# A change to a kernel

A Trainium2 kernel in raw Bass. Each change is traced through the code before it is run; then its result is given, and at the end why.

## The inputs

From the reference program:

~~~python
D_MODEL = 1024
BATCH = 1
SEQ = 1024
DEPTH = 1
DEC_BATCH = 1
DEC_SEQ = 512
PAST_LEN = 128
MLA_HEADS = 4
MLA_NOPE = 128
MLA_ROPE = 64
MLA_VDIM = 128
MLA_Q_LORA = 256
MLA_KV_LORA = 128
MLA_WIDTH = MLA_HEADS * MLA_VDIM
MLA_SCALE = (MLA_NOPE + MLA_ROPE) ** -0.5
ROPE_BASE = 10000.0
Q_BLOCK = 128
POOL_WINDOWS = (2, 4, 8, 16)
POOL_GROUPS = len(POOL_WINDOWS)
POOL_WIDTH = D_MODEL // 4
POOL_GROUP_DIM = POOL_WIDTH // POOL_GROUPS
GLA_HEADS = 4
GLA_WIDTH = D_MODEL // 4
GLA_KEY = GLA_WIDTH // 2
GLA_DK = GLA_KEY // GLA_HEADS
GLA_DV = GLA_WIDTH // GLA_HEADS
GLA_GATE_RANK = 16
GLA_GATE_NORM = 16.0
GLA_CHUNK = 64
MIX_WIDTH = MLA_WIDTH + POOL_WIDTH + GLA_WIDTH
NORM_EPS = 1e-6
IN_SIZES = (MLA_Q_LORA, MLA_KV_LORA, MLA_ROPE, MLA_WIDTH,
            POOL_WIDTH, POOL_WIDTH,
            GLA_KEY, GLA_KEY, GLA_WIDTH, GLA_GATE_RANK, GLA_GATE_RANK, GLA_WIDTH)
IN_COLS = sum(IN_SIZES)
IN_SPLITS = tuple(int(v) for v in np.cumsum(IN_SIZES)[:-1])
def setup_inputs(seed: int = 0) -> dict:
    key = jax.random.key(seed)
    ks = jax.random.split(key, 20)
    f32 = jnp.float32
    def nrm(k, shape, fan_in):
        return jax.random.normal(k, shape, f32) * (fan_in ** -0.5)
    def gain(k, shape):
        return 1.0 + 0.02 * jax.random.normal(k, shape, f32)
    return {
        "x_prompt": jax.random.normal(ks[0], (BATCH, SEQ, D_MODEL), f32),
        "x_sample": jax.random.normal(ks[1], (DEC_BATCH, DEC_SEQ, D_MODEL), f32),
        "norm_g": gain(ks[2], (DEPTH, D_MODEL)),
        "w_in": nrm(ks[3], (DEPTH, D_MODEL, IN_COLS), D_MODEL),
        "q_norm_g": gain(ks[4], (DEPTH, MLA_Q_LORA)),
        "w_uq": nrm(ks[5], (DEPTH, MLA_Q_LORA, MLA_HEADS * (MLA_NOPE + MLA_ROPE)), MLA_Q_LORA),
        "kv_norm_g": gain(ks[6], (DEPTH, MLA_KV_LORA)),
        "w_ukv": nrm(ks[7], (DEPTH, MLA_KV_LORA, MLA_HEADS * (MLA_NOPE + MLA_VDIM)), MLA_KV_LORA),
        "w_pool": nrm(ks[8], (DEPTH, POOL_GROUPS, POOL_GROUP_DIM, POOL_GROUP_DIM), POOL_GROUP_DIM),
        "pool_scale": gain(ks[9], (DEPTH, POOL_WIDTH)),
        "gk_up_fwd": nrm(ks[10], (DEPTH, GLA_GATE_RANK, GLA_KEY), GLA_GATE_RANK),
        "gk_bias_fwd": 0.1 * jax.random.normal(ks[11], (DEPTH, GLA_KEY), f32),
        "gk_up_bwd": nrm(ks[12], (DEPTH, GLA_GATE_RANK, GLA_KEY), GLA_GATE_RANK),
        "gk_bias_bwd": 0.1 * jax.random.normal(ks[13], (DEPTH, GLA_KEY), f32),
        "gla_norm_g": gain(ks[14], (DEPTH, GLA_DV)),
        "w_out": nrm(ks[15], (DEPTH, MIX_WIDTH, D_MODEL), MIX_WIDTH),
        "final_norm_g": gain(ks[16], (D_MODEL,)),
    }
def setup_inputs(seed=0):
    import zlib
    import numpy as np
    out = dict(_drawn_inputs(seed))
    spreads = {}
    factors = {'norm_g': 4.099,
     'q_norm_g': 34.569,
     'kv_norm_g': 31.957,
     'pool_scale': 85.51,
     'gk_up_fwd': 2.953,
     'gk_bias_fwd': 34.724,
     'gk_up_bwd': 2.968,
     'gk_bias_bwd': 35.704,
     'gla_norm_g': 200.0,
     'final_norm_g': 23.486}
    for name, (base, spread) in spreads.items():
        noise = np.random.default_rng([zlib.crc32(name.encode()), seed]).standard_normal(out[name].shape)
        drawn = base * np.exp(spread * noise) if base else spread * noise
        out[name] = __import__('jax').numpy.asarray(drawn.astype(out[name].dtype))
    for name, factor in factors.items():
        out[name] = (out[name] * factor).astype(out[name].dtype)
    return out
~~~

## The kernel

This version passes the check below. Parts that the changes do not touch are left out, as marked.

~~~python
from contextlib import ExitStack
from dataclasses import dataclass
import concourse.bass as bass
from concourse import mybir
F32 = mybir.dt.float32
F32R = mybir.dt.float32r
ALU = mybir.AluOpType
ACT = mybir.ActivationFunctionType
AX_X = mybir.AxisListType.X
P = 128
D_MODEL = 1024
SEQS = ((0, 1024), (1024, 512))
NT = 1536
TILES = NT // P
KT = D_MODEL // P
BLK = 512
TB = NT // BLK
EPS = 1e-6
Z_LR, Z_K, Z_Q, Z_V, Z_U, Z_CQ, Z_CKV = 0, 1, 2, 3, 5, 7, 9
# ... lines 20 to 23 left out
CHUNK = 64
CHUNKS = NT // CHUNK
# ... lines 26 to 32 left out
H_BYTES = KT * NT * 4
# ... lines 34 to 37 left out
class Region:
    def __init__(self, nc, at, end=SBUF_BYTES):
        self.nc, self.at, self.end = nc, at, end
        self.base = -(-nc.sbuf_base // 64) * 64
    def __call__(self, name, shape, dtype=F32):
        size = 4
        for n in shape[1:]:
            size *= n
        at, self.at = self.at, self.at + -(-size // 32) * 32
        assert self.at <= self.end, (name, self.at, self.end)
        return self.nc.alloc_sbuf_tensor_at(name, shape, dtype, offset=self.base + at)
def product(nc, out, a_hi, a_lo, b_hi, b_lo, first=True, last=True):
    nc.tensor.matmul(out, a_hi, b_hi, start=first, stop=False)
    nc.tensor.matmul(out, a_hi, b_lo, start=False, stop=False)
    return nc.tensor.matmul(out, a_lo, b_hi, start=False, stop=last)
X_SLOTS = 4
# ... lines 54 to 58 left out
ORDER = (Z_LR, Z_U, Z_U + 1, Z_K, Z_V, Z_V + 1, Z_Q) + tuple(range(Z_FIRST_GATE, Z_FIRST_GATE + 6)) + \
    (Z_CKV + Z_GATES, Z_CQ + Z_GATES, Z_CQ + Z_GATES + 1, Z_FIRST_GATE + 6, Z_FIRST_GATE + 7)
GATES_AT = (7, 8, 9, 10, 11, 12, 16, 17)
CKV_AT, CQ_AT = 13, 14
# ... lines 63 to 68 stand in the diff
HALF_ROPE = ROPE // 2
MLA_SCALE = (NOPE + ROPE) ** -0.5
SPLITS = (32, 16, 8, 4, 2, 1)
LEVELS = len(SPLITS) + 1
DIAGONAL = len(SPLITS)
DK, DV = 32, 64
# ... lines 75 to 77 left out
UNIT = 2 * P
UNITS = NT // UNIT
UNIT_CHUNKS = UNIT // CHUNK
# ... lines 81 to 96 left out
def phase_front(nc, cx, block, dram, gates_dram, mix_dram, k_rope_dram, rope_dram, h_hi, h_lo, z, psum, ident, sums, keep):
    with ExitStack() as mem:
        sem = cx.semaphore
        sb = Region(nc, AFTER_Z + 2 * H_BYTES, SUMS_AT)
        w_first = sb("z_w_raw", [P, D_MODEL])
        w_hi = sb("z_w_hi", [P, 2, D_MODEL], F32R)
        w_lo = sb("z_w_lo", [P, 2, D_MODEL], F32R)
# ... lines 104 to 118 left out
        rstd = sb("n_rstd", [P, TILES])
# ... lines 120 to 136 left out
        x_in = norm("n_x_in", [P, X_SLOTS, D_MODEL])
        x_norm = norm("n_x_norm", [P, 2, D_MODEL])
        g_row = norm("n_g_row", [P, D_MODEL])
# ... lines 140 to 147 left out
        for slot in range(2):
            q_level.append(main(f"g_q_level{slot}", [P, len(SPLITS), UNIT]))
            k_level.append(main(f"g_k_level{slot}", [P, len(SPLITS), UNIT]))
        q_ends = main("g_q_ends", [P, 2, 2, UNIT])
# ... lines 152 to 160 left out
        k_swapped = Region(nc, Z_Q * NT * 4, (Z_Q + 1) * NT * 4)("p_k_swapped", [ROPE, NT])
        tables = Region(nc, SUMS_AT)
        cos, sin = tables("p_cos", [P, NT]), tables("p_sin", [P, NT])
        over_first = Region(nc, AFTER_Z + 2 * H_BYTES, AFTER_Z + 2 * H_BYTES + D_MODEL * 4)
# ... lines 165 to 171 left out
        w_hi_at = AFTER_Z + 2 * H_BYTES + D_MODEL * 4
        rope_at = [[w_hi_at, w_hi_at + BLK * 4, w_hi_at + 2 * D_MODEL * 4, w_hi_at + 2 * D_MODEL * 4 + BLK * 4],
                   [AFTER_Z + n * NT * 4 for n in range(4)], [AFTER_Z + H_BYTES + n * NT * 4 for n in range(4)]]
        rope_parts = [[Region(nc, at)(f"p_rope{tb}{n}", [P, BLK]) for n, at in enumerate(rope_at[tb])] for tb in range(TB)]
        rope_split = [[Region(nc, at)(f"p_rope_split{tb}{n}", [P, BLK], F32R) for n, at in enumerate(rope_at[tb])]
                      for tb in range(TB)]
# ... lines 178 to 183 stand in the diff
        values = z[:, Z_V:Z_V + 2, :]
        x_loaded = [sem(f"n_x_loaded{s}") for s in range(X_SLOTS)]
        g_loaded = sem("n_g_loaded")
# ... lines 187 to 191 left out
        half_normal = sem("n_half_normal")
        squares_done = sem("n_squares_done")
        eps_added = sem("n_eps_added")
        rstd_ready = sem("n_rstd_ready")
        norm_ready = sem("n_norm_ready")
        turned = sem("n_turned")
        hi_ready = sem("n_hi_ready")
        lo_ready = sem("n_lo_ready")
        w_loaded = [sem(f"z_w_loaded{s}") for s in range(2)]
        gate_stored = [sem(f"z_gate_stored{s}") for s in range(2)]
        w_hi_ready = sem("z_w_hi_ready")
        w_lo_ready = sem("z_w_lo_ready")
        z_done = sem("z_done")
        z_emptied = sem("z_emptied")
# ... lines 206 to 212 stand in the diff
        gate_mm = sem("z_gate_mm")
        biased = sem("z_biased")
        soft_step = sem("z_soft_step")
# ... lines 216 to 278 left out
        mixed = sem("g_mixed")
        EARLY_CONSTS, MASKS = 11, 1
        STEPS_IN_MASK = LEVELS - 1
# ... lines 282 to 288 stand in the diff
            ap = ap[:, u * UNIT_CHUNKS:(u + 1) * UNIT_CHUNKS, shift:shift + CHUNK]
            return ap.rearrange("p c (n a h) -> p c n a h", a=2, h=h)[:, :, :, half, :]
        def bound(ap, u, h):
# ... lines 292 to 299 left out
        def unit_tokens(u):
            return slice(u * UNIT, (u + 1) * UNIT)
# ... lines 302 to 304 left out
        def _(sp):
            def load_x(n):
                if n >= X_SLOTS:
                    sp.wait_ge(norm_ready, n - X_SLOTS + 1)
                sp.dma_start(x_in[:, n % X_SLOTS, :], dram["x"][n * P:(n + 1) * P, :]).then_inc(x_loaded[n % X_SLOTS], 16)
            def load_w(o):
                if o >= 2:
                    sp.wait_ge(w_lo_ready, 1 if o == 2 else o)
# ... lines 313 to 323 left out
            for n in range(X_SLOTS, TILES):
# ... lines 325 to 335 left out
                sp.dma_start(gate_up[at:at + 2 * GATE_RANK, :, :], dram["gate_up"]).then_inc(early_loaded, 16)
            for tb in range(TB):
# ... lines 338 to 347 stand in the diff
                load_w(o)
                if o == 6:
# ... lines 350 to 377 left out
            sp.wait_ge(w_lo_ready, Z_TILES)
# ... lines 379 to 381 left out
            for tb in range(TB):
                t = slice(tb * BLK, (tb + 1) * BLK)
                for n, (part, ready) in enumerate(((1, rope_hi), (3, rope_hi), (0, rope_lo), (2, rope_lo))):
                    sp.wait_ge(ready, 2 * tb + n % 2 + 1)
                    sp.dma_start(rope_dram[n, :, t],
                                 rope_split[tb][part][:, :].bitcast(F32)).then_inc(rope_stored[tb], 16)
        @block.scalar
        def _(act):
# ... lines 390 to 400 stand in the diff
                                         ACT.Copy).then_inc(hi_ready, 1)
            def split_hi(o):
# ... lines 403 to 405 left out
                nc.scalar.activation(w_hi[:, o % 2, :], raw_of(o)[:, :], ACT.Copy).then_inc(w_hi_ready, 1)
            def empty(i):
# ... lines 408 to 420 left out
                elif tile == Z_Q:
                    nc.scalar.activation(z[:, Z_Q, t], bank, ACT.Copy, scale=2.0 * GLA_Q_SCALE).then_inc(z_emptied, 1)
                elif CKV_AT <= o < CKV_AT + 3:
# ... lines 424 to 430 left out
                    else:
                        nc.scalar.activation(keep.cq_hi[:, o - CQ_AT, t], bank, ACT.Copy,
                                             scale=q_gain[:, o - CQ_AT:o - CQ_AT + 1])
# ... lines 434 to 437 left out
                    nc.scalar.activation((squares_first if b < 2 else stage)[:, b % 2, :], bank, ACT.Square,
                                         scale=P ** -0.5 if o == CKV_AT else (2 * P) ** -0.5).then_inc(z_emptied, 1)
# ... lines 440 to 479 left out
            def take_q_mean():
                act.wait_ge(sq_mm, SQUARES)
                nc.scalar.activation(rstd[:, :], psum[:, 7, 0:TILES], ACT.Copy).then_inc(prepared, 1)
# ... lines 483 to 490 left out
            def soften():
                act.wait_ge(biased, 2 * TB)
                act.wait_ge(w_lo_ready, 2)
                for d in range(2):
                    nc.scalar.activation(soft[d][:, :], log_gate[:, d, :], ACT.Abs).then_inc(soft_step, 1)
                for d in range(2):
                    act.wait_ge(soft_step, d + 1)
                    nc.scalar.activation(soft[d][:, :], soft[d][:, :], ACT.Exp, scale=-1.0).then_inc(soft_step, 1)
# ... lines 499 to 508 left out
            def decay_keys(n):
# ... lines 510 to 518 left out
                nc.scalar.activation(k_decayed[:, n % 2, :].rearrange("p (c t) -> p c t", t=CHUNK), source,
                                     ACT.Exp, scale=GATE_SCALE).then_inc(k_exp_done, 1)
# ... lines 521 to 537 left out
            def exponentials(u):
                s = u % 2
                for g in range(GROUPS):
# ... lines 541 to 544 left out
                    nc.scalar.activation(k_level[s][:, group(g), :], k_level[s][:, group(g), :], ACT.Exp, scale=GATE_SCALE)\
                      .then_inc(key_exp_done, 1)
            def end_exponentials(u):
                s, chunks = u % 2, slice(u * UNIT_CHUNKS, (u + 1) * UNIT_CHUNKS)
                act.wait_ge(ends_expo, u + 1)
                nc.scalar.activation(q_ends[:, s, 0, :].rearrange("p (c t) -> p c t", t=CHUNK), sums[FWD][:, chunks, 1:],
                                     ACT.Exp, scale=GATE_SCALE).then_inc(ends_exp_done, 1)
                nc.scalar.activation(q_ends[:, s, 1, :], q_ends[:, s, 1, :], ACT.Exp, scale=GATE_SCALE)\
# ... lines 553 to 558 left out
            def take_rows(t):
# ... lines 560 to 566 left out
                nc.scalar.activation(o_squares[:, :, :], o_rows[:, t % 2, :, :], ACT.Square, scale=DV ** -0.5).then_inc(o_squared, 1)
            def take_outputs(b):
                act.wait_ge(o_turned, 4 * b + 4)
                for a in range(2):
                    nc.scalar.activation(values[:, a, b * BLK:(b + 1) * BLK], psum[:, 6 + a, :], ACT.Copy, scale=gla_gain[:, 0:1])\
                      .then_inc(mixed, 1)
            act.dma_start(g_in[0:1, :], dram["norm_g"].rearrange("(a d) -> a d", a=1)).then_inc(g_loaded, 16)
            act.dma_start(ident[:, :], dram["ident"]).then_inc(ident_loaded, 16)
# ... lines 575 to 582 stand in the diff
            for n in range(2, TILES):
                take_hi(n)
                if n + 2 < TILES:
# ... lines 586 to 669 left out
        def _(pool):
            def invert_root(n):
                pool.wait_ge(squares_done, n + 1)
                nc.gpsimd.tensor_tensor(rstd[:, n:n + 1], mean_sq[:, n:n + 1], eps[:, :], ALU.add).then_inc(eps_added, 1)
                pool.wait_ge(eps_added, n + 1)
                nc.gpsimd.tensor_tensor(rstd[:, n:n + 1], rstd[:, n:n + 1], minus_half[:, :], ALU.pow)\
                  .then_inc(rstd_ready, 1)
            def split_lo(o):
                if o == 0:
                    pool.wait_ge(norm_ready, 2)
                pool.wait_ge(w_hi_ready, o + 1)
                nc.gpsimd.tensor_tensor(w_lo[:, o % 2, :], raw_of(o)[:, :], w_hi[:, o % 2, :].bitcast(F32),
                                        ALU.subtract).then_inc(w_lo_ready, 1)
# ... lines 683 to 687 left out
            def key_exponents(u):
# ... lines 689 to 694 left out
                for g in range(GROUPS):
                    for n in range(IN_GROUP * g, IN_GROUP * (g + 1)):
# ... lines 697 to 699 left out
                        ins = nc.gpsimd.tensor_tensor(to(k_level[u % 2], n, h, 1), part(sums[BWD], u, h, 1, 0),
                                                      bound(sums[BWD], u, h), ALU.subtract)
                    ins.then_inc(key_expo, 1)
            def weight_keys(u):
                for g in range(GROUPS):
                    pool.wait_ge(key_exp_done, GROUPS * u + g + 1)
                    nc.gpsimd.tensor_tensor(k_level[u % 2][:, group(g), :], k_level[u % 2][:, group(g), :],
                                            k[:, unit_tokens(u)].unsqueeze(1).broadcast_to([P, IN_GROUP, UNIT]),
                                            ALU.mult).then_inc(k_ready, 1)
# ... lines 709 to 715 left out
            for n in range(TILES):
                invert_root(n)
                if n == 1:
                    split_lo(0)
# ... lines 720 to 722 left out
            def lay_out_pool(u):
# ... lines 724 to 728 left out
                nc.gpsimd.memset(even[:, POOL_AT[1] - 2 * POOL_PAD:POOL_AT[1]], 0.0)
                nc.gpsimd.memset(even[:, PADDED - POOL_PAD:], 0.0)
                pool.wait_ge(z_emptied, TB * (u + 2))
# ... lines 732 to 738 stand in the diff
            pool.wait_ge(stack_step, 1)
# ... lines 740 to 745 stand in the diff
            split_lo(4)
            split_lo(5)
            weight_decayed(0)
            weight_decayed(1)
            split_lo(6)
# ... lines 751 to 755 left out
            split_lo(7)
            weight_keys(0)
            key_exponents(1)
            split_lo(8)
            weight_keys(1)
            for u in range(2, UNITS):
# ... lines 762 to 764 left out
                split_lo(u + 7)
# ... lines 766 to 777 left out
            split_lo(13)
            invert_rows(9)
            invert_rows(10)
            split_lo(14)
# ... lines 782 to 784 left out
            split_lo(15)
            invert_means(mean_sq, 0)
            split_lo(16)
            pool.wait_ge(prepared, CKV)
            subtract(keep.ckv_lo[:, :], ckv[:, :], keep.ckv_hi[:, :]).then_inc(ckv_lo_ready, 1)
            split_lo(17)
            pool.wait_ge(prepared, K_ROPE)
            subtract(keep.k_rope_lo[0:ROPE, :], k_swapped[:, :], keep.k_rope[0:ROPE, :]).then_inc(k_rope_lo, 1)
            invert_means(rstd, 1)
            pool.wait_ge(root_step, 4)
            nc.gpsimd.tensor_scalar(keep.q_scale[:, :], rstd[:, :], MLA_SCALE, None, ALU.mult).then_inc(root_step, 1)
# ... lines 796 to 798 left out
        def _(dve):
            def normalise(n):
                dve.wait_ge(rstd_ready, n + 1)
# ... lines 802 to 810 stand in the diff
            def add_bias(n):
                d, tb = n // TB, n % TB
                dve.wait_ge(gate_mm, n + 1)
                nc.vector.tensor_scalar(log_gate[:, d, tb * BLK:(tb + 1) * BLK], psum[:, 6 + n % 2, :],
                                        gate_bias[:, d:d + 1], None, ALU.add).then_inc(biased, 1)
            def add_up_gates(d):
# ... lines 817 to 825 left out
                nc.vector.tensor_tensor_scan(flat, scan_keep[:, :], flat, 0.0, ALU.mult, ALU.add).then_inc(log_step, 1)
# ... lines 827 to 833 left out
            steps = [0]
            def step(instruction):
                steps[0] += 1
                instruction.then_inc(pool_step, 1)
                dve.wait_ge(pool_step, steps[0])
# ... lines 839 to 870 left out
            def weight_queries(u):
                if u % 2 == 0:
                    dve.wait_ge(z_emptied, 6 * TB + u // 2 + 1)
                for g in range(GROUPS):
                    dve.wait_ge(q_exp_done, GROUPS * u + g + 1)
                    nc.vector.scalar_tensor_tensor(
                        out=q_level[u % 2][:, group(g), :], in0=q_level[u % 2][:, group(g), :], scalar=0.5,
                        in1=q[:, unit_tokens(u)].unsqueeze(1).broadcast_to([P, IN_GROUP, UNIT]),
                        op0=ALU.mult, op1=ALU.mult).then_inc(q_ready, 1)
# ... lines 880 to 888 left out
            def weight_ends(u):
                s = u % 2
                dve.wait_ge(ends_exp_done, 2 * u + 2)
                nc.vector.scalar_tensor_tensor(
                    out=q_ends[:, s, :, :], in0=q_ends[:, s, :, :], scalar=0.5,
                    in1=q[:, unit_tokens(u)].unsqueeze(1).broadcast_to([P, 2, UNIT]),
                    op0=ALU.mult, op1=ALU.mult).then_inc(ends_ready, 1)
            def scan_states(d):
# ... lines 897 to 900 left out
                done = CHUNKS * d
                last = [0, 0]
                for n in range(max(counts)):
                    for run, count in enumerate(counts):
# ... lines 905 to 912 left out
                        else:
                            dve.wait_ge(state_step, last[run])
# ... lines 915 to 918 left out
                        done += 1
                        last[run] = done
# ... lines 921 to 937 left out
            def scale_rows(t):
                rows = o_rows[:, t % 2, :, :]
                dve.wait_ge(o_inverted, t + 1)
                nc.vector.tensor_tensor(rows, rows, stats[:, t % 2, :].unsqueeze(2).broadcast_to([P, HEADS, DV]), ALU.mult)\
# ... lines 942 to 944 left out
            for half, done in enumerate((half_normal, norm_ready)):
                cols = slice(half * BLK, (half + 1) * BLK)
                dve.wait_ge(g_spread, half + 1)
                nc.vector.tensor_copy(g_row[:, cols], psum[:, half, :]).then_inc(g_copied, 1)
                dve.wait_ge(g_copied, half + 1)
# ... lines 950 to 958 stand in the diff
            nc.vector.tensor_tensor(w_lo[:, 1, :], raw_of(1)[:, :], w_hi[:, 1, :].bitcast(F32), ALU.subtract).then_inc(w_lo_ready, 1)
            normalise(3)
            for n in range(2, TILES):
                if 4 <= n + 1 < TILES:
                    normalise(n + 1)
                take_lo(n)
            dve.wait_ge(early_loaded, 16 * EARLY_CONSTS)
            def split_lr(tb):
                rows, t = slice(4 * GATE_RANK, 6 * GATE_RANK), slice(tb * BLK, (tb + 1) * BLK)
                dve.wait_ge(z_emptied, 2 * tb + 1)
                nc.vector.tensor_tensor(lr_rest[rows, t], z[rows, Z_LR, t], lr_stack[rows, t].bitcast(F32), ALU.subtract)\
# ... lines 970 to 1013 left out
            def normalise_kv():
                dve.wait_ge(turned_over, KV_ROWS_TURNED)
                nc.vector.scalar_tensor_tensor(out=ckv[:, :].rearrange("p (a t) -> p a t", a=TB),
                                               in0=ckv[:, :].rearrange("p (a t) -> p a t", a=TB), scalar=kv_gain[:, 0:1],
                                               in1=psum[:, 4:7, :], op0=ALU.mult, op1=ALU.mult).then_inc(ckv_ready, 1)
            def weight_k():
# ... lines 1020 to 1022 left out
                nc.vector.tensor_tensor(k_swapped[:, :], k_swapped[:, :], sin[0:ROPE, :], ALU.mult).then_inc(k_step, 1)
                nc.vector.tensor_tensor(k_raw[:, :], k_raw[:, :], cos[0:ROPE, :], ALU.mult).then_inc(k_step, 1)
# ... lines 1025 to 1035 left out
            def rotate(tb):
                t, parts = slice(tb * BLK, (tb + 1) * BLK), rope_parts[tb]
# ... lines 1038 to 1040 left out
                for part, (half, table) in zip(parts, ((one, cos), (two, sin), (two, cos), (one, sin))):
                    nc.vector.tensor_tensor(part[:, :], half, table[:, t], ALU.mult).then_inc(rope_step, 1)
                for n, op in enumerate((ALU.subtract, ALU.add)):
                    dve.wait_ge(rope_step, 4 * tb + 2 * n + 2)
                    nc.vector.tensor_tensor(parts[2 * n][:, :], parts[2 * n][:, :], parts[2 * n + 1][:, :], op).then_inc(rope_turned, 1)
            def split_rope(tb):
                parts, split = rope_parts[tb], rope_split[tb]
                for n in range(2):
                    dve.wait_ge(rope_hi, 2 * tb + n + 1)
                    nc.vector.tensor_tensor(split[2 * n][:, :], parts[2 * n][:, :], split[2 * n + 1][:, :].bitcast(F32),
# ... lines 1051 to 1066 left out
            rotate(2)
            split_rope(1)
            split_rope(2)
# ... lines 1070 to 1085 stand in the diff
                                                 ident[:, :])
                    mm.then_inc(turned, 1)
            def project(i, first, last):
                o, tb = EARLY_BLOCKS[i] if i < EARLY else (i // TB, i % TB)
                t = slice(tb * BLK, (tb + 1) * BLK)
                if first == 0:
                    pe.wait_ge(w_lo_ready, o + 1)
# ... lines 1093 to 1096 left out
                for k in range(first, last):
                    c = slice(k * P, (k + 1) * P)
                    mm = product(nc, psum[:, bank_of(i), :], w_hi[:, o % 2, c], w_lo[:, o % 2, c],
                                 h_hi[:, k, t], h_lo[:, k, t], k == 0, k == KT - 1)
                if last == KT:
                    mm.then_inc(z_done, 1)
            def make_gates(n):
# ... lines 1104 to 1110 stand in the diff
                nc.tensor.matmul(psum[:, 6 + n % 2, :], gate_stack[:, d, :], lr_stack[:, tb * BLK:(tb + 1) * BLK],
                                 start=True, stop=True).then_inc(gate_mm, 1)
            def turn_values(n):
# ... lines 1114 to 1117 left out
                for a in range(4):
                    t = (2 * n + a // 2) * P
                    mm = nc.tensor.transpose(psum[:, 4 + n % 2, a * P:(a + 1) * P], z[:, Z_V + a % 2, t:t + P], ident[:, :])
                mm.then_inc(v_mm, 1)
            def turn_keys(n):
# ... lines 1123 to 1127 left out
                for a in range(4):
                    mm = nc.tensor.transpose(psum[:, 6 + n % 2, a * P:(a + 1) * P], k_decayed[:, n % 2, a * P:(a + 1) * P],
                                             ident[:, :])
                mm.then_inc(k_mm, 1)
            def pool_heads(b):
# ... lines 1133 to 1137 left out
                for m in range(2):
                    mm = nc.tensor.matmul(psum[:, 2 + m, :], w_pool[:, m, :], z[:, Z_U + m, b * BLK:(b + 1) * BLK],
                                          start=True, stop=True)
                mm.then_inc(pool_mm, 1)
            def add_up(n):
# ... lines 1143 to 1150 left out
                for a in range(4):
                    t = 4 * tb + a
                    for head in range(HEADS):
                        cols = slice(DK * head, DK * (head + 1))
                        for half in range(2):
                            rows = slice(CHUNK * half, CHUNK * (half + 1))
                            at = (t % 8) * DV
                            mm = nc.tensor.matmul(psum[cols, 2 + 2 * (t // 8) + half, at:at + DV],
# ... lines 1159 to 1161 left out
                mm.then_inc(kv_mm, 1)
            def compare(t):
# ... lines 1164 to 1171 left out
                for n in range(LEVELS):
                    for head in range(HEADS):
                        rows = slice(DK * head, DK * (head + 1))
                        for half in range(2):
# ... lines 1176 to 1181 left out
                            mm = nc.tensor.matmul(psum[CHUNK * half:CHUNK * (half + 1), 2 + head, n * CHUNK:(n + 1) * CHUNK],
                                                  keys, moving, start=True, stop=True, skip_group_check=True)
                mm.then_inc(attn_mm, 1)
            def output(t):
# ... lines 1186 to 1205 left out
                for head in range(HEADS):
                    for half in range(2):
                        rows = slice(CHUNK * half, CHUNK * (half + 1))
                        mm = nc.tensor.matmul(row_out(head, half), attn[rows, t % 2, head, :],
                                              values[rows, head // 2, t * P + (head % 2) * DV:t * P + (head % 2 + 1) * DV],
                                              start=(head, half) in fresh, stop=True, skip_group_check=True)
                mm.then_inc(o_mm, 1)
            def turn_rows(t):
# ... lines 1214 to 1218 left out
                for a in range(2):
                    mm = nc.tensor.transpose(psum[:, 6 + a, (t % 4) * P:(t % 4 + 1) * P],
                                             o_rows[:, t % 2, 2 * a:2 * a + 2, :].rearrange("p h e -> p (h e)"), ident[:, :])
                mm.then_inc(o_turned, 1)
            def sum_latent_squares(b):
# ... lines 1224 to 1230 left out
                for a in range(4):
                    mm = nc.tensor.matmul(psum[:, bank, 4 * tb + a:4 * tb + a + 1], (squares_first if b < 2 else stage)[:, b % 2, a * P:(a + 1) * P],
                                          ones[:, :], start=(b in (0, TB) and a == 0), stop=(b in (TB - 1, SQUARES - 1) and a == 3),
                                          skip_group_check=True)
                mm.then_inc(sq_mm, 1)
            def make_w_q():
                pe.wait_ge(mla_weights_loaded, 48)
                for h in range(HEADS):
                    for n in range(2):
                        at = (2 * h + n) % 4 * P
                        mm = nc.tensor.matmul(psum[:, 4 + h // 2, at:at + P], w_uq_t[:, h, n, :], w_uk_t[:, h, :],
                                              start=True, stop=True)
                mm.then_inc(turned_over, 1)
            def turn_to_bank(source):
                for t in range(TILES):
                    mm = nc.tensor.transpose(psum[:, 4 + t // 4, (t % 4) * P:(t % 4 + 1) * P], source[:, t * P:(t + 1) * P],
                                             ident[:, :])
                return mm
            def rope_queries(tb):
# ... lines 1250 to 1258 left out
                for n in range(2):
                    for c in range(2):
                        mm = product(nc, psum[:, bank + n, :], w_rope_hi[:, n, c, :], w_rope_lo[:, n, c, :],
                                     keep.cq_hi[:, c, t], keep.cq_lo[:, c, t], c == 0, c == 1)
                mm.then_inc(rope_mm, 1)
# ... lines 1264 to 1277 left out
            def mixing(i, half):
# ... lines 1279 to 1309 left out
                    compare(p // 3)
                if p >= 2 and p % 3 == 2 and p // 3 < TILES + 2:
                    if p // 3 >= 2:
# ... lines 1313 to 1329 stand in the diff
                    nc.tensor.matmul(psum[:, 5, :], idle[:, 0:P], idle[:, :], start=True, stop=True)
            pe.wait_ge(idle_set, 2)
            keep_running(3)
            pe.wait_ge(g_loaded, 16)
            for half in range(2):
                nc.tensor.matmul(psum[:, half, :], g_ones[0:1, :], g_in[0:1, half * BLK:(half + 1) * BLK], start=True, stop=True)\
                  .then_inc(g_spread, 1)
            pe.wait_ge(ident_loaded, 16)
# ... lines 1338 to 1351 stand in the diff
                mixing(i, 0)
                prepare_attention(i, 0)
                if i == 20:
# ... lines 1355 to 1360 left out
                project(i, 4, KT)
        return FrontDone(z_emptied, gate_stored, mix_stored, pool_stored, rope_stored, rope_step, root_step, ckv_lo_ready,
                         k_rope_lo, k_padded, k_stacked, w_q_lo_ready, w_v_lo_ready)
STATE_AT = AFTER_Z + 2 * H_BYTES + D_MODEL * 4 + 4 * D_MODEL * 4 + 2 * BLK * 4
# ... lines 1365 to 1390 left out
class MlaKeep:
    def __init__(self, nc):
# ... lines 1393 to 1436 left out
        halves = [home(f"o_w_hi{n}", [P, BLK], F32R) for n, home in enumerate(homes)]
# ... lines 1438 to 1442 left out
PAIR = 2 * P
# ... lines 1444 to 1471 left out
def phase_mla_attend(nc, cx, block, front, rope_dram, gates_dram, mix_dram, w_out_dram, w_out_loaded, gate_loaded, mix_loaded, psum,
                     ident, keep):
    with ExitStack() as mem:
        sem = cx.semaphore
# ... lines 1476 to 1494 left out
        turned = sem("a_turned")
# ... lines 1496 to 1515 left out
        def _(sp):
# ... lines 1517 to 1529 left out
            for h in range(HEADS):
                for b in range(TB):
                    if (h, b) == (HEADS - 1, 1):
# ... lines 1533 to 1536 left out
                        sp.wait_ge(turned, QUERY_END[HEADS - 1, TB - 1])
# ... lines 1538 to 1543 left out
        def _(pool):
# ... lines 1545 to 1548 left out
            for k in range(KT):
# ... lines 1550 to 1553 left out
                if k == 7:
                    pool.wait_ge(gate_turned, 1)
                    nc.gpsimd.tensor_scalar(mix_gates, mix_gates, 1.0, 0.5, ALU.add, ALU.mult).then_inc(first_step, 1)
# ... lines 1557 to 1564 left out
                for half in range(2):
                    cols = slice(half * BLK, (half + 1) * BLK)
# ... lines 1567 to 1572 left out
            nc.gpsimd.tensor_scalar(heads_gates, heads_gates, 1.0, 0.5, ALU.add, ALU.mult).then_inc(first_step, 1)
# ... lines 1574 to 1576 left out
        def _(act):
            def turn_mix_gates():
                act.wait_ge(first_step, 1)
                gates = keep.gate_first[:, 4:KT, :]
                nc.scalar.activation(gates, gates, ACT.Tanh, scale=0.5).then_inc(gate_turned, 1)
            def turn_heads_gates():
                act.wait_ge(first_step, 4)
                gates = keep.gate_first[:, 0:4, :]
                nc.scalar.activation(gates, gates, ACT.Tanh, scale=0.5).then_inc(gate_opened, 1)
# ... lines 1586 to 1593 left out
            def project(h, b):
                act.wait_ge(turned, QUERY_END[h, b])
# ... lines 1596 to 1601 left out
            def exponentials(m):
# ... lines 1603 to 1605 left out
                if m >= SLOTS:
                    act.wait_ge(turned, TILE_END[m - SLOTS])
                nc.scalar.activation(weights[:, m % SLOTS, 0:count * P].rearrange("p (a k) -> p a k", k=BLK),
                                     psum[:, banks, :], ACT.Exp, bias=bias[:, m:m + 1],
                                     scale=keep.q_scale[:, tile:tile + 1], accum_out=total[:, m:m + 1])\
                  .then_inc(exp_done, 1)
            def take_turned(tile):
# ... lines 1613 to 1618 left out
                for n, item in turned_banks(tile):
                    act.wait_ge(turned, item)
# ... lines 1621 to 1646 left out
        def _(dve):
# ... lines 1648 to 1656 left out
            for m in range(STEPS + GATHER_LAG):
                if m < STEPS:
# ... lines 1659 to 1664 left out
                    nc.vector.tensor_scalar(bias[:, m:m + 1], top[:, m:m + 1], keep.q_scale[:, tile:tile + 1], -1.0,
                                            ALU.mult, ALU.mult).then_inc(bias_ready, 1)
                for p in pair_at(m, GATHER_LAG):
# ... lines 1668 to 1671 left out
                    nc.vector.tensor_tensor(keep.mixed[:, h, t:t + PAIR], psum[:, 6 + p % 2, :PAIR],
                                            share_row[:, p % 2, :], ALU.mult).then_inc(gathered, 1)
# ... lines 1674 to 1699 left out
        def _(pe):
            def project(h, b):
# ... lines 1702 to 1705 left out
                for k in range(2):
                    mm = product(nc, psum[:, 4 + item % 2, :], keep.w_q_hi[:, h, k, :], keep.w_q_lo[:, h, k, :],
                                 keep.cq_hi[:, k, t], keep.cq_lo[:, k, t], k == 0, k == 1)
                mm.then_inc(turned, 1)
            def scores(m):
# ... lines 1711 to 1718 left out
                for n in range(count // 4):
# ... lines 1720 to 1723 left out
                    mm = nc.tensor.matmul(out, q_rope[:, q], keep.k_rope_lo[:, k], start=False, stop=True)
                mm.then_inc(scores_done, 1)
            def turn(m):
                pe.wait_ge(exp_done, m + 1)
                for n, item in turned_banks(m):
                    pe.wait_ge(turned_lo_ready, item - 2)
                    for k in range(4):
                        mm = nc.tensor.transpose(psum[:, 4 + item % 2, k * P:(k + 1) * P],
                                                 weights[:, m % SLOTS, (4 * n + k) * P:(4 * n + k + 1) * P], ident[:, :])
                    mm.then_inc(turned, 1)
            def values(p):
# ... lines 1735 to 1738 left out
                for k in range(count):
                    mm = product(nc, psum[:, 6 + p % 2, :PAIR], keep.tokens_hi[:, first + k, :],
# ... lines 1741 to 1752 left out
            def multiply_first(n):
# ... lines 1754 to 1757 left out
                mm = product(nc, psum[:, 1 + 2 * half, :], keep.first_hi[:, k, :], keep.first_lo[:, k, :],
# ... lines 1759 to 1786 left out
def phase_output(nc, cx, block, attend, w_loaded, first_gate_loaded, first_mix_loaded, gates_dram, mix_dram, final_g_dram, x_dram, y_dram,
                 keep, psum):
    with ExitStack() as mem:
        sem = cx.semaphore
        mla_mixed, w_hi, w_lo = keep.mixed, keep.w_out_hi, keep.w_out_lo
        m_hi, m_lo = keep.heads_hi, keep.heads_lo
        over_k_rope = Region(nc, Z_AT + 2 * D_MODEL * 4, 2 * NT * 4)
        g_row = over_k_rope("o_g_row", [P, D_MODEL])
        over_turned = Region(nc, keep.turned_at, AFTER_Z + 2 * H_BYTES)
        x_in = over_turned("o_x_in", [P, 2, D_MODEL])
# ... lines 1797 to 1801 left out
        rstd = over_turned("o_rstd", [P, 2])
# ... lines 1803 to 1815 left out
        squares_done = sem("o_squares_done")
        eps_added = sem("o_eps_added")
        rstd_ready = sem("o_rstd_ready")
# ... lines 1819 to 1878 left out
        def _(act):
# ... lines 1880 to 1883 left out
            def take_hi(i, s, first):
                n = 2 * i + s
                if not first:
                    act.wait_ge(out_mm, 2 * n - 2)
                act.wait_ge(gated, 2 * n + 1)
                nc.scalar.activation(m_hi[:, s, 0:4, :], mla_mixed[:, :, rows_of(n)], ACT.Copy).then_inc(m_hi_ready, 1)
                act.wait_ge(gated, 2 * n + 2)
                nc.scalar.activation(m_hi[:, s, 4:8, :], mix[s][:, :, :], ACT.Copy).then_inc(m_hi_ready, 1)
# ... lines 1892 to 1921 left out
            for half, total in enumerate((mean_half[:, :], mean_sq[:, 1:2])):
                cols = slice(half * BLK, (half + 1) * BLK)
# ... lines 1924 to 1926 left out
            for half in range(2):
                cols = slice(half * BLK, (half + 1) * BLK)
# ... lines 1929 to 1934 left out
            def take_lo(i, s):
                n = 2 * i + s
                dve.wait_ge(m_hi_ready, 2 * n + 1)
                nc.vector.tensor_tensor(m_lo[:, s, 0:4, :], mla_mixed[:, :, rows_of(n)], m_hi[:, s, 0:4, :].bitcast(F32),
                                        ALU.subtract).then_inc(m_lo_ready, 1)
                dve.wait_ge(m_hi_ready, 2 * n + 2)
                nc.vector.tensor_tensor(m_lo[:, s, 4:8, :], mix[s][:, :, :], m_hi[:, s, 4:8, :].bitcast(F32),
                                        ALU.subtract).then_inc(m_lo_ready, 1)
# ... lines 1943 to 1952 left out
            def normalise(i, s):
                n = 2 * i + s
                dve.wait_ge(rstd_ready, n + 1)
                nc.vector.scalar_tensor_tensor(out=y[:, s, :], in0=y[:, s, :], scalar=rstd[:, s:s + 1],
                                               in1=g_row[:, :], op0=ALU.mult, op1=ALU.mult).then_inc(y_ready, 1)
# ... lines 1958 to 2007 left out
        psum = whole.enter_context(nc.psum_tensor("psum", [P, 8, BLK], F32))
# ... lines 2009 to 2015 left out
        h_hi = h_mem("h_hi", [P, KT, NT], F32R)
        h_lo = h_mem("h_lo", [P, KT, NT], F32R)
# ... lines 2018 to 2112 left out
~~~

## The check

Each version is built for the chip and then run in the instruction-level simulator with its race detector on. The run must end, and the outputs must be finite and agree with the reference within bounds. A version can fail by a data race, a semaphore race, a deadlock, NaN or inf, wrong values, a read of memory that it has not written, or a refusal by the build. The simulator fills memory that was never written with NaN and refuses most reads of bytes that still belong to an earlier tile. The race detector takes semaphore waits and drains, with what follows from them, as order. Queue order serves between TensorE's matmuls and transposes, except in the row-tile case below; on another engine it does not order a compute instruction's write after an earlier compute instruction's read, whatever the distance. It also counts as data races, when nothing orders them, two engines on one PSUM bank and 32-partition quadrant, reads included; two matmuls from different row tiles of one tiling mode into one bank and quadrant; and two Pool instructions in which different Q7 cores both read or both write the same 16 partitions, the cores being counted from each operand's start partition. A wait on an engine's compute instruction covers its earlier compute instructions. Most reads of SBUF or PSUM bytes last written under another tensor's name are refused, padding included.

## Change 1, to the kernel above

~~~diff
--- before.py
+++ after.py
@@ -63,6 +63,7 @@
 GATE_PLACE = (0, 1, 2, 3, 6, 7, 4, 5)
 BLOCKS = Z_TILES * TB
 EARLY = len(EARLY_BLOCKS)
+HIGH, H_LOW, W_LOW = range(3)
 def last_block_of(o):
     return {0: 4, 1: 5}.get(o, TB * o + TB - 1)
 NOPE, ROPE = 128, 64
@@ -178,6 +179,7 @@
         rope_parts_free = (TB * 17, TB * 17 + 1, TB * 17 + 1)
         q, k = z[:, Z_Q, :], z[:, Z_K, :]
         idle = Region(nc, Z_V * NT * 4, (Z_V + 1) * NT * 4)("z_idle", [P, BLK], F32R)
+        squares_out = Region(nc, Z_LR * NT * 4, Z_Q * NT * 4)("n_squares_out", [P, 2, D_MODEL])
         over_v = Region(nc, (Z_V + 1) * NT * 4, (Z_V + 2) * NT * 4)
         g_in, g_ones = over_v("n_g_in", [P, D_MODEL]), over_v("n_g_ones", [P, P])
         gate_stack = over_v("z_gate_stack", [P, 2, P], F32R)
@@ -206,7 +208,7 @@
         k_rope_stored = sem("z_k_rope_stored")
         stack_step = sem("z_stack_step")
         lr_lo_ready = sem("z_lr_lo_ready")
-        lr_stacked = sem("z_lr_stacked")
+        lr_stacked = [sem(f"z_lr_stacked{n}") for n in range(2)]
         early_loaded = sem("z_early_loaded")
         masks_loaded = sem("g_masks_loaded")
         keep_set = sem("z_keep_set")
@@ -282,7 +284,9 @@
         KEEP_STEPS = 2
         O_STEPS = 2
         def turned_bank(n, half):
-            return (2 if n == 1 else 6) + half
+            return {1: 2, 3: 2, 5: 4, 7: 4}.get(n, 6) + half
+        def early_place(n, half):
+            return 2 * half + n + 1 if n < 2 else 2 * n + half + 1
         def raw_of(o):
             return w_second if o == 1 else w_first
         def part(ap, u, h, half, shift):
@@ -338,10 +342,10 @@
                 t, rows = slice(tb * BLK, (tb + 1) * BLK), slice(4 * GATE_RANK, 6 * GATE_RANK)
                 sp.wait_ge(lr_lo_ready, tb + 1)
                 sp.dma_start(lr_stack[0:2 * GATE_RANK, t].bitcast(F32), lr_stack[rows, t].bitcast(F32))\
-                  .then_inc(lr_stacked, 16)
+                  .then_inc(lr_stacked[tb // 2], 16)
                 for at in (2 * GATE_RANK, 6 * GATE_RANK):
                     sp.dma_start(lr_stack[at:at + 2 * GATE_RANK, t].bitcast(F32), lr_rest[rows, t].bitcast(F32))\
-                      .then_inc(lr_stacked, 16)
+                      .then_inc(lr_stacked[tb // 2], 16)
             sp.wait_ge(z_emptied, 5)
             sp.dma_start(k_rope_dram[:, :], z[0:4 * GATE_RANK, Z_LR, :]).then_inc(k_rope_stored, 16)
             for o in range(3, Z_TILES):
@@ -390,11 +394,11 @@
             def square(n):
                 act.wait_ge(x_loaded[n % X_SLOTS], 16 * (n // X_SLOTS) + 16)
                 if n >= 2:
-                    act.wait_ge(turned, 2 * n - 2)
-                nc.scalar.activation(x_norm[:, n % 2, :], x_in[:, n % X_SLOTS, :], ACT.Square, scale=D_MODEL ** -0.5,
+                    act.wait_ge(squares_done, n - 1)
+                nc.scalar.activation(squares_out[:, n % 2, :], x_in[:, n % X_SLOTS, :], ACT.Square, scale=D_MODEL ** -0.5,
                                      accum_out=mean_sq[:, n:n + 1]).then_inc(squares_done, 1)
-            def take_hi(n):
-                for half in range(2):
+            def take_hi(n, halves=(0, 1)):
+                for half in halves:
                     act.wait_ge(turned, 2 * n + half + 1)
                     nc.scalar.activation(h_hi[:, 4 * half:4 * half + 4, n * P:(n + 1) * P],
                                          psum[:, turned_bank(n, half), :].rearrange("p (k t) -> p k t", k=4),
@@ -575,8 +579,9 @@
             square(0)
             square(1)
             split_hi(0)
-            take_hi(0)
-            take_hi(1)
+            for half in range(2):
+                take_hi(0, (half,))
+                take_hi(1, (half,))
             square(2)
             split_hi(1)
             square(3)
@@ -732,7 +737,6 @@
                 for (t0, n), at in zip(SEQS, POOL_AT):
                     ins = nc.gpsimd.tensor_copy(even[:, at:at + n], z[:, Z_U + u, t0:t0 + n])
                 ins.then_inc(pool_padded, 1)
-            split_lo(2)
             pool.wait_ge(early_loaded, 16 * EARLY_CONSTS)
             low = slice(4 * GATE_RANK, P)
             nc.gpsimd.tensor_copy(gate_stack[:, :, :], gate_up[:, :, :]).then_inc(stack_step, 1)
@@ -740,6 +744,7 @@
             nc.gpsimd.tensor_tensor(gate_stack[low, :, :], gate_up[low, :, :], gate_stack[low, :, :].bitcast(F32),
                                     ALU.subtract).then_inc(stack_step, 1)
             pool.wait_ge(stack_step, 2)
+            split_lo(2)
             split_lo(3)
             lay_out_pool(0)
             lay_out_pool(1)
@@ -802,9 +807,9 @@
                 nc.vector.scalar_tensor_tensor(out=x_norm[:, n % 2, :], in0=x_in[:, n % X_SLOTS, :],
                                                scalar=rstd[:, n:n + 1], in1=g_row[:, :],
                                                op0=ALU.mult, op1=ALU.mult).then_inc(norm_ready, 1)
-            def take_lo(n):
-                for half in range(2):
-                    dve.wait_ge(hi_ready, 2 * n + half + 1)
+            def take_lo(n, halves=(0, 1)):
+                for half in halves:
+                    dve.wait_ge(hi_ready, early_place(n, half))
                     at = (slice(None), slice(4 * half, 4 * half + 4), slice(n * P, (n + 1) * P))
                     nc.vector.tensor_tensor(h_lo[at], psum[:, turned_bank(n, half), :].rearrange("p (k t) -> p k t", k=4),
                                             h_hi[at].bitcast(F32), ALU.subtract).then_inc(lo_ready, 1)
@@ -950,9 +955,14 @@
                 dve.wait_ge(rstd_ready, 1)
                 nc.vector.scalar_tensor_tensor(out=x_norm[:, 0, cols], in0=x_in[:, 0, cols], scalar=rstd[:, 0:1],
                                                in1=g_row[:, cols], op0=ALU.mult, op1=ALU.mult).then_inc(done, 1)
-            normalise(1)
-            take_lo(0)
-            take_lo(1)
+            dve.wait_ge(rstd_ready, 2)
+            for half, done in enumerate((half_normal, norm_ready)):
+                cols = slice(half * BLK, (half + 1) * BLK)
+                nc.vector.scalar_tensor_tensor(out=x_norm[:, 1, cols], in0=x_in[:, 1, cols], scalar=rstd[:, 1:2],
+                                               in1=g_row[:, cols], op0=ALU.mult, op1=ALU.mult).then_inc(done, 1)
+            for half in range(2):
+                take_lo(0, (half,))
+                take_lo(1, (half,))
             normalise(2)
             dve.wait_ge(w_hi_ready, 2)
             dve.wait_ge(w_lo_ready, 1)
@@ -1070,16 +1080,18 @@
         @block.tensor
         def _(pe):
             def turn(n):
-                if n == 0:
-                    pe.wait_ge(half_normal, 1)
+                if n < 2:
+                    pe.wait_ge(half_normal, n + 1)
                 else:
                     pe.wait_ge(norm_ready, n + 1)
                 for half in range(2):
-                    if n == 0 and half:
-                        keep_running(1)
-                        pe.wait_ge(norm_ready, 1)
-                    if n >= 2:
-                        pe.wait_ge(lo_ready, 2 * n - 1 + half)
+                    if n < 2 and half:
+                        if n == 0:
+                            keep_running(1)
+                        pe.wait_ge(norm_ready, n + 1)
+                    before = [m for m in range(n) if turned_bank(m, half) == turned_bank(n, half)]
+                    if before:
+                        pe.wait_ge(lo_ready, early_place(before[-1], half))
                     for k in range(4):
                         mm = nc.tensor.transpose(psum[:, turned_bank(n, half), k * P:(k + 1) * P],
                                                  x_norm[:, n % 2, (4 * half + k) * P:(4 * half + k + 1) * P],
@@ -1104,7 +1116,8 @@
                 d, tb = n // TB, n % TB
                 if n == 0:
                     pe.wait_ge(stack_step, 2)
-                    pe.wait_ge(lr_stacked, 16 * 3 * TB)
+                if n < TB:
+                    pe.wait_ge(lr_stacked[tb // 2], 16 * 3 * (1 if tb == 2 else 2))
                     pe.wait_ge(lo_ready, 2 * TILES)
                 if n >= 2:
                     pe.wait_ge(biased, n - 1)
@@ -1313,17 +1326,27 @@
                         turn_rows(p // 3 - 2)
                     if p // 3 < TILES:
                         output(p // 3)
-            def project_early(j, start, stop):
+            def project_early(j, steps):
                 o, tb, part = j % 2, j // 4, j // 2 % 2
                 i = 2 * tb + o
                 t = slice(tb * BLK + part * UNIT, tb * BLK + (part + 1) * UNIT)
-                pe.wait_ge(w_lo_ready, o + 1)
-                pe.wait_ge(lo_ready, 8 * tb + 4 * part + 4)
-                for k in range(start, stop):
-                    c = slice(k * P, (k + 1) * P)
-                    mm = product(nc, psum[:, i, part * UNIT:(part + 1) * UNIT], w_hi[:, o, c], w_lo[:, o, c],
-                                 h_hi[:, k, t], h_lo[:, k, t], k == 0, k == KT - 1)
-                if part and stop == KT:
+                last = W_LOW if j == 1 else H_LOW
+                parts = 8 * tb + 4 * part + 4
+                for kind, start, stop in steps:
+                    if kind == HIGH:
+                        pe.wait_ge(w_hi_ready, o + 1)
+                        pe.wait_ge(hi_ready, stop // 2 if j == 0 else parts)
+                    if kind == W_LOW:
+                        pe.wait_ge(w_lo_ready, o + 1)
+                    if kind == H_LOW:
+                        pe.wait_ge(lo_ready, stop // 2 if j == 0 else parts)
+                    for k in range(start, stop):
+                        c = slice(k * P, (k + 1) * P)
+                        mm = nc.tensor.matmul(psum[:, i, part * UNIT:(part + 1) * UNIT],
+                                              (w_lo if kind == W_LOW else w_hi)[:, o, c],
+                                              (h_lo if kind == H_LOW else h_hi)[:, k, t],
+                                              start=kind == HIGH and k == 0, stop=kind == last and k == KT - 1)
+                if part:
                     mm.then_inc(z_done, 1)
             def keep_running(count):
                 for _ in range(count):
@@ -1338,14 +1361,14 @@
             turn(0)
             turn(1)
             keep_running(2)
-            project_early(0, 0, KT)
+            project_early(0, ((HIGH, 0, 4), (HIGH, 4, KT), (H_LOW, 0, 4), (W_LOW, 0, KT), (H_LOW, 4, KT)))
             turn(2)
-            project_early(1, 0, 4)
+            project_early(1, ((HIGH, 0, KT), (H_LOW, 0, KT)))
             turn(3)
-            project_early(1, 4, KT)
+            project_early(1, ((W_LOW, 0, KT),))
             turn(4)
             for j in range(2, 2 * EARLY):
-                project_early(j, 0, KT)
+                project_early(j, ((HIGH, 0, KT), (W_LOW, 0, KT), (H_LOW, 0, KT)))
                 if j + 3 < TILES:
                     turn(j + 3)
             for i in range(EARLY, BLOCKS):
~~~

### Trace

1. Hunks in order.
- Constants `HIGH, H_LOW, W_LOW`.
- New tensor `squares_out` [P, 2, 1024] over z tiles `Z_LR` and `Z_K`.
- `lr_stacked` becomes two semaphores, indexed `tb // 2`.
- `turned_bank`: tiles 1, 3 use banks 2/3, tiles 5, 7 use banks 4/5, the rest 6/7; new `early_place`.
- `square` writes `squares_out` and waits `squares_done` instead of `turned`.
- `take_hi`, `take_lo` interleave tiles 0 and 1 by half.
- Pool: `split_lo(2)` moves after the `gate_stack` steps.
- DVE: tile 1 is normalised in halves (`half_normal`, `norm_ready`).
- PE: `turn` waits, `make_gates` waits, `project_early` split into kinds.

2. `squares_out` size: 2·1024·4 = 8192 bytes in a region of 2·1536·4 = 12288; it fits. It is written and never read. `squares_done >= n-1` means square(n-2), the last writer of slot `n % 2`, is complete. z tile 0 is first written by `empty` on ACT after `z_done`; ACT issues square(11) at n = 9, before `take_hi(10)`. PE waits on `hi_ready` or `lo_ready` for later tiles, which covers earlier ACT instructions; the place of `empty(0)` in the ACT stream is left out.

3. Does `hi_ready` match `early_place`? ACT order: (0,0), (1,0), (0,1), (1,1) gives 1, 2, 3, 4. `early_place(0,0)=1`, `(1,0)=2`, `(0,1)=3`, `(1,1)=4`, `(2,0)=5`. DVE increments `lo_ready` in the same order. They agree. `turned` counts (0,0)=1, (0,1)=2, (1,0)=3, (1,1)=4, which is `2n+half+1` as `take_hi` waits.

4. The removed wait. Before, `square(n)` for n ≥ 2 waited `turned >= 2n-2`, that is, the end of turn(n-2), the PE read of `x_norm[:, n % 2]`. `normalise(n)` writes `x_norm[:, n % 2, :]` and begins with `dve.wait_ge(rstd_ready, n + 1)`. The chain turn(n-2) → square(n) → `invert_root(n)` → normalise(n) ordered that write after the PE read. The shown lines 800 to 804 of `normalise` hold only that wait before the instruction; the hunk's context starts at line 802, directly after it. Is each write still ordered?

5. n = 2: DVE runs `take_lo` for all four halves first, the last waiting `hi_ready >= 4`; `take_hi(1,(1,))` waited `turned >= 4`. turn(0) and turn(1) are complete. n = 3 comes later on DVE and needs turn(1): covered by the same wait.

6. n = 4: the DVE loop at n = 2 has `4 <= 3` false and runs `take_lo(2)`, waiting `hi_ready >= 6`, hence `turned >= 6`, the end of turn(2). At n = 3 it runs normalise(4) on slot 0, last read by turn(2). Ordered.

7. n = 5: at loop n = 4, `take_lo(3)` has waited `hi_ready >= 8`, hence `turned >= 8`, the end of turn(3). Slot 1 is free. In general normalise(n+1) follows `take_lo(n-1)`, which implies turn(n-1) complete; the last, normalise(11), follows `take_lo(9)`. The suspicion closes. The `x_in` reload waits `norm_ready`, which follows `rstd_ready` and so the square; tile 1's second half covers its first.

8. PSUM banks of `turn`. Tile 1 on banks 2/3 has no `before`, as in the old code only a wait for n ≥ 2 existed; `norm_ready`/`half_normal` order it. turn(2): before = 0, waits `lo_ready >= 1`, then 3. turn(3): before = 1, waits 2, then 4. turn(4): before = 2, waits 5, 6. turn(5): banks 4/5, no wait needed for an earlier tile; bank 5 was written by `keep_running`, PE in order. turn(6): before 4, waits 9, 10. turn(7): before 5, waits 11, 12. turn(8): before 6; 9: before 8; 10: 9; 11: 10. `take_lo` follows `take_hi` of the same half, so both readers are covered.

9. Do the early projections collide? `project_early(j)` writes bank `i = 2*tb + o`, with tb = j // 4. `last_block_of` gives 4 and 5 for o = 0, 1, so six early blocks, j up to 11, banks 0 to 5. Bank 2 is first written at j = 4: its first wait is `hi_ready >= parts = 8+0+4 = 12`, and then the HIGH matmuls write bank 2. The last readers of bank 2 are `take_hi(3)` and `take_lo(3)` half 0 (`lo_ready` 7). PE order: turn(4), pe(2), turn(5), pe(3), turn(6), pe(4). pe(2) has parts = 8 and its H_LOW step waits `lo_ready >= 8`. Banks 2 and 3 are free for j = 4, 5.

10. Banks 4/5: first written at j = 8 (bank 4), j = 9 (bank 5). Tile 7's lo is counts 15, 16. pe(6) has parts = 8+4+4 = 16 and waits `lo_ready >= 16`. Closed. turn(7) comes after pe(4), before j = 8. turn(3) writes banks 2/3 while groups in banks 0, 1 are open: the Trainium skill, "PSUM — Partial Sum Buffer", limits the clearing to the bank written. part 1's `start` clears bank bits after part 0 has finished, data kept. Banks 0/1 at j = 0, 1: the `g_row` copies precede `take_lo`; `hi_ready >= 2` follows `turned >= 3`, hence `half_normal >= 2`, issued after `g_copied >= 2`. Ordered.

11. Operand waits at j = 0 (tiles 0, 1): HIGH 0..4 waits `hi_ready >= 2` (both half 0), HIGH 4..8 waits 4; H_LOW waits `lo_ready >= 2`, then 4; W_LOW waits `w_lo_ready >= 1`. All three products over all k are present; `stop` falls on H_LOW k = 7. At j = 1 the group ends on W_LOW with `w_lo_ready >= 2`; part = 0, so no `z_done` in either call. For part 1, one increment each, as before.

12. Cycles? pe(1) HIGH waits `w_hi_ready >= 2`: `split_hi(1)` on ACT follows square(2), which now needs only x. DVE: normalise(2), `w_lo[:,1]`, normalise(3), `take_lo(2)`. turn(3) needs normalise(3), which needs square(3) and Pool's `invert_root(3)` after `split_lo(0)` (`norm_ready >= 2`, met). turn(j+3) needs normalise(j+3), which follows `take_lo(j+1)`; pe(j) needs tiles up to 2·(j//2)+1: j = 8 needs tile 9 (parts 20), and turn(9) came after pe(6); j = 10 needs tile 11 (parts 24), turned after pe(8). No cycle.

13. `lr_stacked`: index 0 receives 6 DMAs (96), index 1 receives 3 (48). The waits are 96 for tb 0, 1 and 48 for tb 2, each the full total. The Trainium skill, "DMA: Bandwidth & Descriptors", warns against partial counts; none occurs.

14. `split_lo(2)` now waits for `early_loaded` no differently than `split_lo(3)`; the `gate_stack` steps now run earlier, waiting `early_loaded`. `gate_stack` lies beside `g_in`, `g_ones` in `over_v`, in distinct bytes. `load_w(2)` waits `w_lo_ready >= 1`; its place against the early loads is left out. `w_lo_ready` order 0, 1, 2: the wait in `split_hi(2)` is left out, unchanged.

15. No fault is shown by the printed lines. The riskiest new accesses are `normalise` without the `turned` chain, closed by `dve.wait_ge(hi_ready, early_place(n, half))`, and the z writes over `squares_out`, whose ordering lines are partly left out: `empty(0)` needs `z_done >= 1`, from pe(2), which covers ACT only to `take_hi(3)`, so later squares depend on the unseen ACT order. The version is expected to pass, with a race there as the main alternative.

Verdict before the run: it passes the check (chance of passing: 66 in 100).

### Result

The version passed the check. It also gave the right result on a Trainium2 chip.

## Why change 1 passed

A near version failed with a data race:

~~~text
PsumBankConflict: PSUM bank conflict (core 0): PE WRITE(psum) and the earlier DVE READ(psum) both use PSUM bank 4, partitions 0-31, and nothing orders them: the earlier instruction is DVE instruction #37 and engine PE is only synchronized with DVE instructions through #36.
Prior Instruction I-1303 : DVE TensorTensor wait:S[n_hi_ready]>=19 out=[dt.float32r@h_lo_52_set+1152:[[12288, 128], [1536, 4], [1, 128]]] in=[dt.float32@psum_set+2048:[[4096, 128], [1, 512]], dt.float32@h_hi_51_set+1152:[[12288, 128], [1536, 4], [1, 128]]] op=AluOpType.subtract  update:S[n_lo_ready]++1
[cut]
~~~

From that version to this one:

~~~diff
--- before.py
+++ after.py
@@ -285,5 +285,5 @@
         O_STEPS = 2
         def turned_bank(n, half):
-            return {1: 2, 3: 2, 5: 4, 7: 4, 9: 4}.get(n, 6) + half
+            return {1: 2, 3: 2, 5: 4, 7: 4}.get(n, 6) + half
         def early_place(n, half):
             return 2 * half + n + 1 if n < 2 else 2 * n + half + 1
~~~

The place that decides is the handover of PSUM banks 4/5 from `turn` to `project_early`. The HIGH matmuls now wait only on `w_hi_ready` and `hi_ready`; `hi_ready` covers ACT's read of a bank but not DVE's `take_lo`. The rule, from the message and from the Trainium skill, "PSUM — Partial Sum Buffer": two engines on one bank and quadrant must be ordered by a semaphore.

With six early blocks (inferred from `last_block_of`), `project_early(8)` has `i = 4` and `parts = 20`. With `{1: 2, 3: 2, 5: 4, 7: 4}` the last tile in banks 4/5 is tile 7 (`lo_ready` 15, 16). `project_early(6)` has already run `pe.wait_ge(lo_ready, stop // 2 if j == 0 else parts)` with 16, so both banks are free.

The near version adds `9: 4`. I-1303 is `take_lo(9)`, half 0: `n_hi_ready>=19` is `early_place(9, 0)`, offset 1152 is 9·128, and psum offset 2048 is bank 4. It brings `lo_ready` to 19. Before `project_early(8)`, PE has seen only `lo_ready >= 18` and `norm_ready >= 11`, both from `turn(10)`; `normalise(10)` is likely #36. The message is cut before the PE write, but the next PE instruction after `turn(10)` is the first HIGH matmul of j = 8, which writes bank 4 after only `w_hi_ready >= 1` and `hi_ready >= 20`. The kernel before the change opened `project_early` with `pe.wait_ge(lo_ready, 8 * tb + 4 * part + 4)` and kept tile 9 on banks 6/7.

The trace in hindsight. Step 10 decided it: tile 7's counts 15, 16 against `lo_ready >= 16` in `project_early(6)`; step 15 did not rank this place as riskiest.

Step 10, "groups in banks 0, 1 are open", is false: at `turn(3)` j = 0 has ended, and only bank 1's group is open. Step 12, "now needs only x", is false: `square(2)` also waits `squares_done >= 1`. Step 9, "its first wait is `hi_ready >= parts`", is false: `pe.wait_ge(w_hi_ready, o + 1)` comes first, which does not change the step's conclusion.

Steps 2, 14 and 15 rested on left-out ACT and SP lines, and step 9 inferred six early blocks from `last_block_of`. The pass settles the doubts about order: the race detector found the z writes over `squares_out` ordered, and no wait cycle arose.

To carry over. When a matmul group's opening wait is weakened from the last reader's semaphore (`lo_ready`) to an earlier reader's (`hi_ready`), list for each PSUM bank its last tenant and check that an earlier PE wait already covers that tenant's DVE read.
